# A change to a kernel

A Trainium2 kernel in raw Bass. Each change is traced through the code before it is run; then its result is given, and at the end why.

## The inputs

From the reference program:

~~~python
D_MODEL = 1024
BATCH = 1
SEQ = 128
DEPTH = 1
DEC_BATCH = 1
DEC_SEQ = 256
PAST_LEN = 128
GRID_W = 64
D_CONV = 512
CONV_W = 3
N_GLA_HEADS = 4
HEAD_DK = 128
HEAD_DV = 128
D_GLA_K = N_GLA_HEADS * HEAD_DK
D_GLA_V = N_GLA_HEADS * HEAD_DV
GLA_RANK = 16
GLA_GATE_NORM = 16.0
GLA_CHUNK = 64
N_EXPERTS = 64
TOP_K = 8
D_EXPERT = 256
D_SHARED = 256
ROUTED_SCALE = 2.5
EPS = 1e-6
SPLIT_SIZES = (D_CONV, D_CONV, D_CONV, D_GLA_K, D_GLA_K, D_GLA_V, D_GLA_V, GLA_RANK, GLA_RANK, D_MODEL, D_MODEL)
D_IN_PROJ = sum(SPLIT_SIZES)
kernel_name = "hybrid_diffusion_conv_gla_moe_step"
_drawn_inputs = setup_inputs
def setup_inputs(seed: int = 0) -> dict:
    key = jax.random.key(seed)
    ks = jax.random.split(key, 32)
    nrm = lambda i, shape, s: jax.random.normal(ks[i], shape, jnp.float32) * s
    L = DEPTH
    return {
        "x_prompt": nrm(0, (BATCH, SEQ, D_MODEL), 1.0),
        "x_sample": nrm(1, (DEC_BATCH, DEC_SEQ, D_MODEL), 1.0),
        "state_gla": nrm(2, (DEC_BATCH, DEPTH, 2, N_GLA_HEADS, HEAD_DK, HEAD_DV), 0.5),
        "c": nrm(3, (DEC_BATCH, D_MODEL), 1.0),
        "c_ctx": nrm(4, (D_MODEL,), 1.0),
        "w_mod": nrm(5, (L, D_MODEL, 6 * D_MODEL), 0.5 * D_MODEL ** -0.5),
        "b_mod": nrm(6, (L, 6 * D_MODEL), 0.02),
        "norm1_w": 1.0 + nrm(7, (L, D_MODEL), 0.02),
        "w_in": nrm(8, (L, D_MODEL, D_IN_PROJ), D_MODEL ** -0.5),
        "conv_w": nrm(9, (L, CONV_W, D_CONV), CONV_W ** -0.5),
        "conv_b": nrm(10, (L, D_CONV), 0.02),
        "w_decay": nrm(11, (L, 2, GLA_RANK, D_GLA_K), GLA_RANK ** -0.5),
        "b_decay": nrm(12, (L, 2, D_GLA_K), 0.1),
        "gla_norm_w": 1.0 + nrm(13, (L, N_GLA_HEADS, HEAD_DV), 0.02),
        "w_br_conv": nrm(14, (L, D_CONV, D_MODEL), D_CONV ** -0.5),
        "w_br_gla": nrm(15, (L, D_GLA_V, D_MODEL), D_GLA_V ** -0.5),
        "w_out": nrm(16, (L, D_MODEL, D_MODEL), D_MODEL ** -0.5),
        "norm2_w": 1.0 + nrm(17, (L, D_MODEL), 0.02),
        "w_router": nrm(18, (L, D_MODEL, N_EXPERTS), D_MODEL ** -0.5),
        "b_router": nrm(19, (L, N_EXPERTS), 0.01),
        "w_gate_e": nrm(20, (L, N_EXPERTS, D_MODEL, D_EXPERT), D_MODEL ** -0.5),
        "w_up_e": nrm(21, (L, N_EXPERTS, D_MODEL, D_EXPERT), D_MODEL ** -0.5),
        "w_down_e": nrm(22, (L, N_EXPERTS, D_EXPERT, D_MODEL), D_EXPERT ** -0.5),
        "w_gate_s": nrm(23, (L, D_MODEL, D_SHARED), D_MODEL ** -0.5),
        "w_up_s": nrm(24, (L, D_MODEL, D_SHARED), D_MODEL ** -0.5),
        "w_down_s": nrm(25, (L, D_SHARED, D_MODEL), D_SHARED ** -0.5),
        "final_norm_w": 1.0 + nrm(26, (D_MODEL,), 0.02),
    }
def setup_inputs(seed=0):
    import zlib
    import numpy as np
    out = dict(_drawn_inputs(seed))
    spreads = {}
    factors = {'state_gla': 7.984,
     'conv_b': 21.588,
     'gla_norm_w': 17.115,
     'final_norm_w': 21.423,
     'norm2_w': 4.194}
    for name, (base, spread) in spreads.items():
        noise = np.random.default_rng([zlib.crc32(name.encode()), seed]).standard_normal(out[name].shape)
        drawn = base * np.exp(spread * noise) if base else spread * noise
        out[name] = __import__('jax').numpy.asarray(drawn.astype(out[name].dtype))
    for name, factor in factors.items():
        out[name] = (out[name] * factor).astype(out[name].dtype)
    return out
~~~

## The kernel

This version passes the check below. Parts that the changes do not touch are left out, as marked.

~~~python
from contextlib import ExitStack
import concourse.bass as bass
from concourse import mybir
F32 = mybir.dt.float32
BF16 = mybir.dt.bfloat16
I32 = mybir.dt.int32
U8 = mybir.dt.uint8
ALU = mybir.AluOpType
ACT = mybir.ActivationFunctionType
AX = mybir.AxisListType
P = 128
D = 1024
KT = D // P
CTX = 128
LAT = 256
TOK = CTX + LAT
NT = TOK // P
SEQ_OF = [0, 1, 1]
ROWS = 128
GRID = 64
DC = 512
CT = DC // P
NH = 4
CHUNK = 64
NCH = TOK // CHUNK
RANK = 16
GATE_NORM = 16.0
NE = 64
TOPK = 8
DE = 256
ROUTED_SCALE = 2.5
EPS = 1e-6
CLAMP = 80.0 * GATE_NORM
C_U, C_GB, C_GC, C_Q, C_K, C_V, C_GO, C_LR = (512 * i for i in range(8))
C_GBC = C_LR + 2 * RANK
C_GBG = C_GBC + D
UNITS = 5
UNIT = 2048
NXS = 6
FAR = 8192.0
BIG, MIDDLE = 8, 24
def plan_quads():
    big = [[(r, 0, 128)] for r in range(BIG)]
    pairs = [[(BIG + i, 0, 96), (NE - 1 - i, 96, 32)] for i in range(MIDDLE - BIG)]
    half = (NE - MIDDLE - len(pairs)) // 2
    pairs += [[(MIDDLE + i, 0, 64), (NE - 1 - len(pairs) - i, 64, 64)] for i in range(half)]
    n = len(big) + len(pairs)
    return [big.pop(0) if -(-i * BIG // n) < -(-(i + 1) * BIG // n) else pairs.pop(0) for i in range(n)]
QUADS = plan_quads()
NQ = len(QUADS)
NARROW = NE - (MIDDLE - BIG)
SCAN = {0: [0, 1, 2, 3, 4, 5], 1: [1, 0, 5, 4, 3, 2]}
LAST = {0: CHUNK - 1, 1: 0}
MID = {0: CHUNK // 2 - 1, 1: CHUNK // 2}
def plan_units():
    units = [("mod", 0, k) for k in range(KT)]
    for name in ("u", "gc", "gb", "k", "q", "v", "go"):
        units += [(name, i) for i in range(2)]
    for name in ("gbc", "gbg"):
        units += [(name, i) for i in range(4)]
    for g in (1, 2):
        units += [("mod", g, k) for k in range(KT)]
    units += [("wbc", 0), ("wbg", 0), ("wbc", 1), ("wbg", 1)]
    units += [("wo", i) for i in range(4)]
    return units
def plan_jobs():
    jobs = [("mod", 0), ("modT",), ("cols",)]
    jobs += [("xT", k) for k in range(KT)]
    jobs += [("lr",)] + [("z", d, h) for d in range(2) for h in range(NH)]
    for name in ("u", "gc", "gb", "k", "q"):
        jobs += [(name, c) for c in range(CT)]
    jobs += [("v", t) for t in range(NT)]
    jobs += [("go", c) for c in range(CT)]
    jobs += [("kt", d, h) for d in range(2) for h in range(NH)]
    for h in range(NH):
        jobs += [("sc", d, h) for d in range(2)]
        jobs += [("up", d, h, i) for d in range(2) for i in range(2)]
        jobs += [("o", h)]
        if h:
            jobs += [("ss", h - 1)]
    jobs += [("ss", NH - 1)]
    jobs += [("gbc", n) for n in range(KT)] + [("gbg", n) for n in range(KT)]
    for g in (1, 2):
        jobs += [("mod", g)]
    jobs += [("bg1", s, i) for s in range(2) for i in range(2)]
    for n in range(KT):
        jobs += [("mc", n), ("mg", n)]
    jobs += [("out", i, t) for i in range(2) for t in range(NT)]
    jobs += [("bg2", s, i) for s in range(2) for i in range(2)]
    for s in range(2):
        for i in range(2):
            jobs += [("ba", s, i), ("bb", s, i)]
    jobs += [("h2T", k) for k in range(KT)]
    jobs += [("r", t) for t in range(NT)]
    jobs += [("sgu", 0), ("cnt",), ("ccol",)] + [("pos", t) for t in range(NT)]
    jobs += [("order",), ("sgu", 1), ("sgu", 2), ("ranks",)]
    jobs += [("shT", t) for t in range(NT)]
    jobs += [("sy", t, i) for t in range(NT) for i in range(2)]
    return jobs
def program(nc, x_prompt, x_sample, state_gla, c, c_ctx, w_mod, b_mod, norm1_w, w_in, conv_w, conv_b,
            w_decay, b_decay, gla_norm_w, w_br_conv, w_br_gla, w_out, norm2_w, w_router, b_router,
            w_gate_e, w_up_e, w_down_e, w_gate_s, w_up_s, w_down_s, final_norm_w,
            y_prompt, y_sample, new_state):
    units = plan_units()
    unit_at = {u: n for n, u in enumerate(units)}
    jobs = plan_jobs()
    bank_of = {j: n % 8 for n, j in enumerate(jobs)}
    turn_of = {j: n // 8 for n, j in enumerate(jobs)}
    h2_dram = nc.dram_tensor("h2_rows", [TOK, D], F32).ap()
    rows_dram = nc.dram_tensor("expert_rows", [TOK * TOPK, D], F32).ap()
    with ExitStack() as ctx:
        def sem(name):
            return ctx.enter_context(nc.semaphore(name))
        SIZE = 53200
        arena = ctx.enter_context(nc.sbuf_tensor("arena", [P, SIZE], F32))
        banks = [ctx.enter_context(nc.psum_tensor(f"bank{i}", [P, 512], F32)) for i in range(8)]
        top = [0]
        def take(n):
            a = top[0]
            top[0] += n
            assert top[0] <= SIZE, (top[0], SIZE)
            return a
        def at(a, *shape):
            n = 1
            for s in shape:
                n *= s
            v = arena[:, a:a + n]
            if len(shape) == 2:
                return v.rearrange("p (a b) -> p a b", b=shape[1])
            if len(shape) == 3:
                return v.rearrange("p (a b c) -> p a b c", b=shape[1], c=shape[2])
            if len(shape) == 4:
                return v.rearrange("p (a b c d) -> p a b c d", b=shape[1], c=shape[2], d=shape[3])
            return v
# ... lines 135 to 164 left out
        g_conv = at(a_fac, KT, TOK)
        g_gla = at(a_fac + 3072, KT, TOK)
# ... lines 167 to 188 left out
        def score_tile(n):
            return at(a_x + 3 * NE * n, NT, NE)
# ... lines 191 to 217 left out
        scond = at(take(16), 2, KT)
# ... lines 219 to 239 left out
        before = arena[:, take(64):top[0]].bitcast(BF16)
# ... lines 241 to 252 left out
        S = {n: sem(n) for n in sem_names}
# ... lines 254 to 256 left out
        def bank(job):
            return banks[bank_of[job]]
        def full(eng, job):
            eng.wait_ge(bank_full[bank_of[job]], turn_of[job] + 1)
        def drained(eng, job):
            eng.wait_ge(bank_free[bank_of[job]], turn_of[job] + 1)
        def free(ins, job):
            ins.then_inc(bank_free[bank_of[job]], 1)
        w_in0, w_mod0 = w_in[0], w_mod[0]
        w_in_col = {"u": C_U, "gb": C_GB, "gc": C_GC, "q": C_Q, "k": C_K, "v": C_V, "go": C_GO,
                    "gbc": C_GBC, "gbg": C_GBG}
        def last_job(u):
            if u[0] == "mod":
                return ("mod", u[1])
            if u[0] in ("wbc", "wbg"):
                return ("m" + u[0][2], 4 * u[1] + 3)
            if u[0] == "wo":
                return ("out", u[1] // 2, NT - 1)
            if u[0] == "v":
                return ("v", NT - 1)
            return (u[0], 2 * u[1] + 1)
        def unit_source(u):
            if u[0] == "mod":
                return w_mod0[:, u[1] * 2048:(u[1] + 1) * 2048].rearrange("(p k) n -> k p n", k=KT)[u[2]]
            if u[0] in ("wbc", "wbg"):
                w = (w_br_conv if u[0] == "wbc" else w_br_gla)[0]
                return w[:, u[1] * 512:(u[1] + 1) * 512].rearrange("(k p) n -> p k n", p=P)
            if u[0] == "wo":
                return w_out[0][:, u[1] * 256:(u[1] + 1) * 256].rearrange("(k p) n -> p k n", p=P)
            c0 = w_in_col[u[0]] + 256 * u[1]
            return w_in0[:, c0:c0 + 256].rearrange("(k p) n -> p k n", p=P)
        def unit_view(u):
            n = unit_at[u]
            v = ring[:, n % UNITS, :]
            if u[0] == "mod":
                return v
            if u[0] in ("wbc", "wbg"):
                return v.rearrange("p (k n) -> p k n", k=4)
            return v.rearrange("p (k n) -> p k n", k=KT)
# ... lines 296 to 299 left out
        X = []
# ... lines 301 to 309 left out
        def tiles(quad):
            if len(quad) == 1:
                return [(0, 128, quad[0][0])]
            step = 64 if quad[0][2] == 64 else 32
            return [(off + d, step, rank) for rank, off, width in quad for d in range(0, width, step)]
        def load_expert(eng, x, e, u):
            for n, w in enumerate((w_gate_e, w_up_e)):
                eng.dma_start(expert_w[:, u, UNIT * n:UNIT * n + UNIT],
                              w[0, bass.ds(e, 1)].rearrange("a (p k) f -> p (a k f)", p=P)).then_inc(x["w_gu"][u], 16)
            eng.dma_start(expert_w[:, u, 2 * UNIT:3 * UNIT],
                          w_down_e[0, bass.ds(e, 1)].rearrange("a (p k) n -> p (a k n)", p=P)).then_inc(x["w_dn"][u], 16)
        def spill(eng, body):
            eng.wait_ge(S["tokens_ready"], 1)
            most = eng.value_load(most_i[0:1, 0:1], min_val=0, max_val=TOK)
            for c in range(TOK // ROWS):
                with eng.If(most > ROWS * c):
                    body(eng, X[1], c)
        def pick(pool, b, s, e):
            return pool.tensor_copy(qv[:, b, s], vals[:, :, bass.ds(e, 1), :].rearrange("p t e v -> p t (e v)"))
        def mark(dve, b, s, off, width):
            return dve.tensor_tensor(onehot[:, b, :, off:off + width],
                                     iota1[:, 0:width].unsqueeze(1).to_broadcast([P, NT, width]),
                                     qv[:, b, s, :, 0:1].to_broadcast([P, NT, width]), ALU.is_equal)
        def table(pe, b, s, off, width):
            for t in range(NT):
                ins = pe.matmul(banks[7][off:off + width, 0:4], onehot[:, b, t, off:off + width], qv[:, b, s, t, :],
                                start=(t == 0), stop=(t == NT - 1))
            return ins
        def row_numbers(dve, b):
            dve.tensor_tensor(rows_i[:, b, :], banks[7][:, 1:3], far, ALU.add)
            return dve.tensor_copy(wt[:, b:b + 1], banks[7][:, 3:4])
        bound = {}
        def gather_rows(pool, x, g, b):
            pool.sem_inc(x["rows_seen"], 1)
            pool.indirect_dma_start(out=x_g[b], out_offset=None, in_=h2_dram,
                                    in_offset=bass.IndirectOffsetOnAxis(ap=rows_i[:, g, 0:1], axis=0),
                                    bounds_check=bound["gather"], oob_is_err=False).then_inc(x["gathered"][b], 16)
        def scatter_rows(pool, x, g, b):
            pool.sem_inc(x["rows_seen"], 1)
            pool.indirect_dma_start(out=rows_dram,
                                    out_offset=bass.IndirectOffsetOnAxis(ap=rows_i[:, g, 1:2], axis=0),
                                    in_=y_e[b], in_offset=None,
                                    bounds_check=bound["scatter"], oob_is_err=False).then_inc(x["scattered"][b], 16)
        def rows_to_features(pe, b):
            for k in range(KT):
                ins = pe.transpose(banks[k // 4][:, P * (k % 4):P * (k % 4) + P], x_g[b][:, P * k:P * k + P], ident)
            return ins
        def features_a(dve):
            return dve.tensor_copy(x_T[:, 0:4, :], banks[0].rearrange("p (k s) -> p k s", s=P))
        def features_b(act):
            return act.activation(x_T[:, 4:8, :], banks[1].rearrange("p (k s) -> p k s", s=P), ACT.Copy)
        def gate_up(pe, bank, parts):
            for k in range(KT):
                for off, width, u in parts:
                    w = expert_w[:, u, 0:2 * UNIT].rearrange("p (m k f) -> p m k f", m=2, f=DE)
                    ins = pe.matmul(bank[off:off + width, :], x_T[:, k, off:off + width], w[:, :, k, :],
                                    start=(k == 0), stop=(k == KT - 1))
            return ins
        def interleaved(a):
            return a.rearrange("s (p k) -> s p k", k=2)
        act_out = act_e.rearrange("s (k p) -> s p k", k=2)
        def silu(act, bank):
            return act.activation(act_out, interleaved(bank[:, 0:DE]), ACT.Silu)
        def silu_product(dve, bank):
            return dve.tensor_tensor(act_out, act_out, interleaved(bank[:, DE:2 * DE]), ALU.mult)
        def act_to_features(pe):
            for k in range(2):
                ins = pe.transpose(banks[4][:, P * k:P * k + P], act_e[:, P * k:P * k + P], ident)
            return ins
        def act_features(act):
            return act.activation(actT_e, banks[4][:, 0:DE], ACT.Copy)
        def down(pe, parts):
            for k in range(2):
                for i in range(2):
                    for off, width, u in parts:
                        w = expert_w[:, u, 2 * UNIT:3 * UNIT].rearrange("p (k n) -> p k n", k=2)
                        ins = pe.matmul(banks[5 + i][off:off + width, :], actT_e[:, P * k + off:P * k + off + width],
                                        w[:, k, 512 * i:512 * i + 512], start=(k == 0), stop=(k == 1))
            return ins
        def weighted_a(dve, b, g):
            return dve.tensor_scalar(y_e[b][:, 0:512], banks[5][:, :], wt[:, g:g + 1], None, ALU.mult)
        def weighted_b(act, b, g):
            return act.activation(y_e[b][:, 512:1024], banks[6][:, :], ACT.Copy, scale=wt[:, g:g + 1])
        def sp_experts(sp, x):
            sp.wait_ge(S["order_ready"], 1)
            for j, (i, rank) in enumerate(experts):
                e = sp.value_load(order_i[0:1, rank:rank + 1], min_val=0, max_val=NE - 1)
                if j == 4:
                    full(sp, ("sy", NT - 1, 1))
                if j >= NXS:
                    sp.wait_ge(x["y_done"], experts[j - NXS][0] + 1)
                load_expert(sp, x, e, j % NXS)
        def pool_experts(pool):
# ... lines 403 to 407 left out
            def prepare(i):
                if i >= 2:
                    pool.wait_ge(x["tab_done"], i - 1)
                for s, (rank, off, width) in enumerate(QUADS[i]):
                    e = pool.value_load(order_i[0:1, rank:rank + 1], min_val=0, max_val=NE - 1)
                    ins = pick(pool, i % 2, s, e)
                ins.then_inc(x["picked"], 1)
            def gather(i):
                if i >= 2:
                    pool.wait_ge(x["xtr_done"], i - 1)
                pool.wait_ge(x["rows_ready"], i + 1)
                gather_rows(pool, x, i % 4, i % 2)
            def scatter(i):
                pool.wait_ge(x["y_a"], i + 1)
                pool.wait_ge(x["y_b"], i + 1)
                scatter_rows(pool, x, i % 4, i % 2)
# ... lines 424 to 435 left out
            for b in range(2):
                pool.wait_ge(x["scattered"][b], 16 * (NQ // 2))
            spill(pool, pool_spill)
            pool.sem_inc(S["moe_done"], 1)
        def pe_experts(pe, x):
            def look_up(i):
                pe.wait_ge(x["onehot_done"], i + 1)
                if i:
                    pe.wait_ge(x["rows_ready"], i)
                for s, (rank, off, width) in enumerate(QUADS[i]):
                    ins = table(pe, i % 2, s, off, width)
                ins.then_inc(x["tab_done"], 1)
            def transpose_x(i):
                pe.wait_ge(x["gathered"][i % 2], 16 * (i // 2 + 1))
                if i:
                    pe.wait_ge(x["xT_a"], i)
                    pe.wait_ge(x["xT_b"], i)
                rows_to_features(pe, i % 2).then_inc(x["xtr_done"], 1)
# ... lines 454 to 480 left out
        def act_experts(act, x):
            def x_half(i):
                act.wait_ge(x["xtr_done"], i + 1)
                if i:
                    act.wait_ge(x["gu_done"], i)
                features_b(act).then_inc(x["xT_b"], 1)
            x_half(0)
            for i in range(NQ):
# ... lines 489 to 500 left out
                if i >= 2:
                    act.wait_ge(x["scattered"][i % 2], 16 * (i // 2))
                weighted_b(act, i % 2, i % 4).then_inc(x["y_b"], 1)
        def dve_experts(dve, x):
            def one_hot(i):
                dve.wait_ge(x["picked"], i + 1)
                if i >= 2:
                    dve.wait_ge(x["tab_done"], i - 1)
                for s, (rank, off, width) in enumerate(QUADS[i]):
                    ins = mark(dve, i % 2, s, off, width)
                ins.then_inc(x["onehot_done"], 1)
            def numbers(i):
                dve.wait_ge(x["tab_done"], i + 1)
                if i >= 4:
                    dve.wait_ge(x["scattered"][i % 2], 16 * (i // 2 - 1))
                row_numbers(dve, i % 4).then_inc(x["rows_ready"], 1)
            def x_half(i):
                dve.wait_ge(x["xtr_done"], i + 1)
                if i:
                    dve.wait_ge(x["gu_done"], i)
                features_a(dve).then_inc(x["xT_a"], 1)
# ... lines 522 to 526 left out
            for i in range(NQ):
# ... lines 528 to 536 left out
                if i >= 2:
                    dve.wait_ge(x["scattered"][i % 2], 16 * (i // 2))
                weighted_a(dve, i % 2, i % 4).then_inc(x["y_a"], 1)
        def sp_spill(sp, x, c):
            if c == 0:
                sp.wait_ge(spill_ready, 1)
            with sp.Fori(0, NE) as e:
                n = e + NE * c
                sp.wait_ge(x["y_done"], n + 1)
                load_expert(sp, x, e, 0)
        def pool_spill(pool, x, c):
            if c == 0:
                pool.sem_inc(spill_ready, 1)
            with pool.Fori(0, NE) as e:
# ... lines 551 to 557 left out
                scatter_rows(pool, x, 0, 0)
                pool.wait_ge(x["scattered"][0], 16 * n + 16)
        def pe_spill(pe, x, c):
            if c == 0:
# ... lines 562 to 579 left out
        def act_spill(act, x, c):
            with act.Fori(0, NE) as e:
                n = e + NE * c
                act.wait_ge(x["xtr_done"], n + 1)
                features_b(act).then_inc(x["xT_b"], 1)
                act.wait_ge(x["gu_done"], n + 1)
                silu(act, banks[2]).then_inc(x["sil_done"], 1)
                act.wait_ge(x["actp_done"], n + 1)
                act_features(act).then_inc(x["actT_done"], 1)
                act.wait_ge(x["y_done"], n + 2)
                weighted_b(act, 0, 0).then_inc(x["y_b"], 1)
# ... lines 591 to 611 left out
        def vector_part_a(dve, link):
# ... lines 613 to 636 left out
            dve.wait_ge(S["mod_b_in"], 16 * 8)
            def mod_bias(g):
                job = ("mod", g)
                full(dve, job)
                for q in range(4):
                    r = slice(32 * q, 32 * q + 2)
                    ins = dve.tensor_tensor(mod_rows[r, g, :], bank(job)[r, :], mod_rows[r, g, :], ALU.add)
                free(ins, job)
                drained(dve, job)
# ... lines 646 to 688 left out
            def chunks(f, d):
                return f[:, d].rearrange("p h (c t) -> p (h c) t", t=CHUNK)
# ... lines 691 to 705 left out
            def rows_of(a):
                return (a[:, 0:CTX], a[:, CTX + 2:].rearrange("p (r t) -> p r t", t=GRID + 2)[:, :, 0:GRID])
            for n in range(CT):
                job = ("gc", n)
                full(dve, job)
                drained(dve, ("u", n))
# ... lines 712 to 717 left out
                drained(dve, job)
            for n in range(CT):
                line = gated_u[:, n, :]
                w = conv_rows - 2
                link(dve.tensor_scalar(conv_acc[:, 0:w], line[:, 1:w + 1], cols[:, 20 + n:21 + n], cols[:, 28 + n:29 + n],
                                       ALU.mult, ALU.add))
                for tap, off in ((0, 0), (2, 2)):
                    link(dve.scalar_tensor_tensor(out=conv_acc[:, 0:w], in0=line[:, off:off + w],
                                                  scalar=cols[:, 16 + 4 * tap + n:17 + 4 * tap + n],
                                                  in1=conv_acc[:, 0:w], op0=ALU.mult, op1=ALU.add))
                drained(dve, ("gb", n))
                ctx_row, lat_rows = rows_of(conv_acc)
                dve.tensor_tensor(y_conv[:, n, 0:CTX], ctx_row, gb_sb[:, n, 0:CTX], ALU.mult)
                link(dve.tensor_tensor(y_conv[:, n, CTX:TOK].rearrange("p (r t) -> p r t", t=GRID), lat_rows,
                                       gb_sb[:, n, CTX:TOK].rearrange("p (r t) -> p r t", t=GRID), ALU.mult))
            dve.sem_inc(S["conv_done"], 1)
            for d in range(2):
                for n, f in enumerate((tail_f, key_f, qry_f, cum)):
                    dve.wait_ge(S["exp_ready"], 4 * d + n + 1)
                    src, job = (kT, ("k", NH - 1)) if n < 2 else (qT, ("q", NH - 1))
                    drained(dve, job)
                    dve.tensor_tensor(f[:, d], f[:, d], src, ALU.mult).then_inc(S["fac_ready"], 1)
            dve.wait_ge(S["state_in"], 16)
            def norms(h):
                job = ("ss", h)
                full(dve, job)
                ins = dve.tensor_scalar(rms_o[:, h, :], bank(job)[:, 0:TOK], 1.0 / P, EPS, ALU.mult, ALU.add)
                free(ins, job)
                drained(dve, job)
            for h in range(NH):
                for d in range(2):
                    job = ("sc", d, h)
# ... lines 750 to 760 left out
                    def step(out, old, n):
                        return dve.scalar_tensor_tensor(out=out, in0=old, scalar=decay[n], in1=up[n],
                                                        op0=ALU.mult, op1=ALU.add)
# ... lines 764 to 771 left out
                dve.wait_ge(S["sq_ready"], h + 1)
                drained(dve, ("go", h))
                ins = dve.scalar_tensor_tensor(out=y_gla[:, h, :], in0=bank(job)[:, 0:TOK], scalar=cols[:, 32 + h:33 + h],
                                               in1=y_gla[:, h, :], op0=ALU.mult, op1=ALU.mult)
                free(ins, job)
                drained(dve, job)
                if h:
                    norms(h - 1)
            dve.sem_inc(S["state_done"], 1)
            norms(NH - 1)
            dve.sem_inc(S["ro_ready"], 1)
            dve.wait_ge(S["sqrt_ready"], 1)
            link(dve.reciprocal(rms_o, rms_o))
            link(dve.tensor_tensor(y_gla, y_gla, rms_o, ALU.mult))
            dve.sem_inc(S["gla_ready"], 1)
            mod_bias(1)
            mod_bias(2)
            dve.wait_ge(S["norm2_in"], 16 * 4)
            for q in range(2):
                r = slice(32 * q, 32 * q + 2)
                link(dve.scalar_tensor_tensor(out=mod_rows[r, 2, :], in0=mod_rows[r, 2, :], scalar=1.0,
                                              in1=norm2_rows[r, :], op0=ALU.add, op1=ALU.mult))
            dve.sem_inc(S["mod_ready"], 1)
            for n in range(KT):
                job = ("mc", n)
                full(dve, job)
                drained(dve, ("gbc", n))
                ins = dve.tensor_tensor(merged[:, n, :], bank(job)[:, 0:TOK], g_conv[:, n, :], ALU.mult)
                free(ins, job)
                job = ("mg", n)
                full(dve, job)
                drained(dve, ("gbg", n))
                ins = dve.tensor_tensor(g_gla[:, n, :], bank(job)[:, 0:TOK], g_gla[:, n, :], ALU.mult)
                free(ins, job)
                drained(dve, job)
                link(dve.tensor_tensor(merged[:, n, :], merged[:, n, :], g_gla[:, n, :], ALU.add))
            dve.sem_inc(S["merged_ready"], 1)
            dve.wait_ge(S["x_again_in"], 32)
# ... lines 810 to 833 left out
                    def by_k(a):
                        return a.rearrange("s (p k) -> s p k", k=KT)
                    def h2_part(t):
                        return h2[:, t, :].rearrange("s (k p) -> s p k", k=KT)[:, 64 * i:64 * i + 64, :]
# ... lines 838 to 959 left out
        def _(sp):
            for n, u in enumerate(units):
                if n >= UNITS:
                    old = units[n - UNITS]
                    if old[0] == "mod" and old[2] < KT - 1:
                        sp.wait_ge(S["mod_unit_used"], (KT - 1) * old[1] + old[2] + 1)
                    else:
                        full(sp, last_job(old))
                sp.dma_start(unit_view(u), unit_source(u)).then_inc(unit_in[n % UNITS], 16)
            sp.wait_ge(S["state_done"], 1)
            sp.dma_start(new_state[0, 0].rearrange("w h k v -> k (w h) v"), new_st).then_inc(S["out_done"], 16)
# ... lines 971 to 985 left out
            for t in range(NT):
                sp.wait_ge(S["final_ready"], t + 1)
                dst = y_prompt[0] if t == 0 else y_sample[0, P * (t - 1):P * t, :]
                sp.dma_start(dst, x1[:, t, :]).then_inc(S["out_done"], 16)
            sp.wait_ge(S["out_done"], 16 * 4)
        @block.gpsimd
        def _(pool):
            count = [0]
            def link(ins):
                count[0] += 1
                ins.then_inc(S["pool_chain"], 1)
                pool.wait_ge(S["pool_chain"], count[0])
# ... lines 998 to 1026 left out
        def _(act):
            count = [0]
            def link(ins):
                count[0] += 1
                ins.then_inc(S["act_chain"], 1)
                act.wait_ge(S["act_chain"], count[0])
            act.dma_start(scond[:, 0, :], c_ctx.rearrange("(p k) -> p k", k=KT)).then_inc(S["small_in"], 16)
            act.dma_start(scond[:, 1, :], c.rearrange("b (p k) -> (b p) k", k=KT)).then_inc(S["small_in"], 16)
            act.dma_start(xn[:, 0, :], x_prompt[0]).then_inc(S["x_in"], 16)
            act.dma_start(xn[:, 1:3, :], x_sample[0].rearrange("(t p) d -> p t d", p=P)).then_inc(S["x_in"], 16)
# ... lines 1037 to 1091 left out
            act.wait_ge(S["conv_done"], 1)
            for name, dst, scale in (("k", kT, 1.0), ("q", qT, float(P) ** -0.5)):
                for n in range(CT):
                    full(act, (name, n))
                    free(act.activation(dst[:, n, :], bank((name, n))[:, 0:TOK], ACT.Copy, scale=scale), (name, n))
            for t in range(NT):
                full(act, ("v", t))
                free(act.activation(v_sb[:, t, :], bank(("v", t))[:, :], ACT.Copy), ("v", t))
            for n in range(CT):
                full(act, ("go", n))
                free(act.activation(y_gla[:, n, :], bank(("go", n))[:, 0:TOK], ACT.Silu), ("go", n))
            for d in range(2):
                for h in range(NH):
                    full(act, ("kt", d, h))
                    free(act.activation(k_tail[:, d, h, :], bank(("kt", d, h))[:, 0:TOK], ACT.Copy), ("kt", d, h))
            for h in range(NH):
                full(act, ("o", h))
                if h >= 2:
                    act.wait_ge(bank_full[bank_of[("ss", h - 2)]], turn_of[("ss", h - 2)] + 1)
                act.activation(squares[:, h % 2, :], bank(("o", h))[:, 0:TOK], ACT.Square).then_inc(S["sq_ready"], 1)
            act.wait_ge(S["ro_ready"], 1)
            act.activation(rms_o, rms_o, ACT.Sqrt).then_inc(S["sqrt_ready"], 1)
            for name, dst in (("gbc", g_conv), ("gbg", g_gla)):
                for n in range(KT):
                    full(act, (name, n))
                    free(act.activation(dst[:, n, :], bank((name, n))[:, 0:TOK], ACT.Sigmoid), (name, n))
            act.dma_start(x1[:, 0, :], x_prompt[0]).then_inc(S["x_again_in"], 16)
            act.dma_start(x1[:, 1:3, :], x_sample[0].rearrange("(t p) d -> p t d", p=P)).then_inc(S["x_again_in"], 16)
            for q in range(2):
                for s in range(2):
                    r = 32 * q + s
                    act.dma_start(norm2_rows[r:r + 1, :], norm2_w[:, 512 * q:512 * q + 512]).then_inc(S["norm2_in"], 16)
            for s in range(2):
                for i in range(2):
                    full(act, ("bg1", s, i))
                    free(act.activation(g1_rows[:, s, 512 * i:512 * i + 512], bank(("bg1", s, i))[:, :], ACT.Copy),
                         ("bg1", s, i))
            for t in range(NT):
                act.wait_ge(S["x1_ready"], NT + t + 1)
                link(act.activation(junk, x1[:, t, :], ACT.Square,
                                    accum_out=stat[:, 8 + t:9 + t]))
            act.sem_inc(S["x1_sq"], 1)
# ... lines 1134 to 1145 left out
            for t in range(NT):
                job = ("r", t)
                full(act, job)
                free(act.activation(scores[:, t, :], bank(job)[:, 0:NE], ACT.Sigmoid), job)
            for t in range(NT):
                full(act, ("sgu", t))
# ... lines 1152 to 1168 left out
        def _(pe):
            used = [0]
            def arrived(u):
                n = unit_at[u]
                pe.wait_ge(unit_in[n % UNITS], 16 * (n // UNITS + 1))
            def start(job):
                if turn_of[job]:
                    pe.wait_ge(bank_free[bank_of[job]], turn_of[job])
                return bank(job)
            def finish(ins, job):
                ins.then_inc(bank_full[bank_of[job]], 1)
            def modulation(g):
                job = ("mod", g)
                ps = start(job)
                for k in range(KT):
                    u = ("mod", g, k)
                    arrived(u)
                    for q in range(4):
                        ins = pe.matmul(ps[32 * q:32 * q + 2, :], scond[:, :, k], unit_view(u)[:, 512 * q:512 * q + 512],
                                        start=(k == 0), stop=(k == KT - 1))
                    if k == KT - 1:
                        finish(ins, job)
                    else:
                        ins.then_inc(S["mod_unit_used"], 1)
            def project(name, ncols):
                for n in range(ncols):
                    job, u = (name, n), (name, n // 2)
                    ps = start(job)
                    arrived(u)
                    w = unit_view(u)
                    for k in range(KT):
                        ins = pe.matmul(ps[:, 0:TOK], w[:, k, P * (n % 2):P * (n % 2) + P], hT[:, k, :],
                                        start=(k == 0), stop=(k == KT - 1))
                    finish(ins, job)
            pe.wait_ge(S["cond_ready"], 1)
            modulation(0)
            pe.wait_ge(S["consts"], 1)
            pe.wait_ge(S["mod_ready"], 1)
            job = ("modT",)
            ps = start(job)
            for b in range(4):
                ins = pe.transpose(ps[:, P * b:P * b + P], mod_rows[:, 0, P * b:P * b + P], ident)
            finish(ins, job)
            job = ("cols",)
            ps = start(job)
            pe.wait_ge(S["small_in"], 16 * 8)
            finish(pe.transpose(ps[:, 0:44], rows_in[0:44, :], ident[0:44, 0:44]), job)
            pe.wait_ge(S["xn_ready"], 1)
            for k in range(KT):
                job = ("xT", k)
                ps = start(job)
                for t in range(NT):
                    ins = pe.transpose(ps[:, P * t:P * t + P], xn[:, t, P * k:P * k + P], ident)
                finish(ins, job)
            job = ("lr",)
            ps = start(job)
            pe.wait_ge(S["lr_in"], 16)
            for k in range(KT):
                drained(pe, ("xT", k))
                ins = pe.matmul(ps[0:32, 0:TOK], lrw[:, k, :], hT[:, k, :], start=(k == 0), stop=(k == KT - 1))
            finish(ins, job)
            drained(pe, ("lr",))
            pe.wait_ge(S["wd_in"], 32)
            for d in range(2):
                for h in range(NH):
                    job = ("z", d, h)
                    ps = start(job)
                    finish(pe.matmul(ps[:, 0:TOK], wd[0:32, d, P * h:P * h + P], lrT[0:32, :], start=True, stop=True), job)
            for name in ("u", "gc", "gb", "k", "q"):
                project(name, CT)
            for t in range(NT):
                job = ("v", t)
                ps = start(job)
                for i in range(2):
                    arrived(("v", i))
                    w = unit_view(("v", i))
                    for k in range(KT):
                        ins = pe.matmul(ps[:, 256 * i:256 * i + 256], hT[:, k, P * t:P * t + P], w[:, k, :],
                                        start=(k == 0), stop=(k == KT - 1))
                finish(ins, job)
            project("go", CT)
            for d in range(2):
                for h in range(NH):
                    job = ("kt", d, h)
                    ps = start(job)
                    pe.wait_ge(S["fac_ready"], 4 * d + 1)
                    for t in range(NT):
                        ins = pe.transpose(ps[:, P * t:P * t + P], tail_f[:, d, h, P * t:P * t + P], ident)
                    finish(ins, job)
            pe.wait_ge(S["fac_ready"], 8)
            pe.wait_ge(S["state_in"], 16)
            drained(pe, ("v", NT - 1))
            def sums(h):
                job = ("ss", h)
                ps = start(job)
                pe.wait_ge(S["sq_ready"], h + 1)
                finish(pe.matmul(ps[:, 0:TOK], ones, squares[:, h % 2, :], start=True, stop=True), job)
            for h in range(NH):
                for d in range(2):
                    job = ("sc", d, h)
                    ps = start(job)
                    for t in range(NT):
                        ins = pe.matmul(ps[:, P * t:P * t + P], key_f[:, d, h, P * t:P * t + P],
                                        qry_f[:, d, h, P * t:P * t + P], start=True, stop=True)
                    finish(ins, job)
                for d in range(2):
                    drained(pe, ("kt", d, h))
# ... lines 1276 to 1286 left out
                for d in range(2):
                    drained(pe, ("sc", d, h))
                    for t in range(NT):
                        pe.matmul(ps[:, P * t:P * t + P], v_sb[:, t, P * h:P * h + P],
                                  masked[:, h % 2, d, P * t:P * t + P],
                                  start=(d == 0 and t == 0), stop=False, skip_group_check=True)
                for d in range(2):
                    for i in range(2):
# ... lines 1295 to 1297 left out
                    starts = [(scan[1], states[:, w, 0, :]), (scan[2], state0[:, w, :]), (scan[3], states[:, w, 1, :]),
                              (scan[4], states[:, w, 2, :]), (scan[5], states[:, w, 3, :])]
                    for n, (ch, st) in enumerate(starts):
                        ins = pe.matmul(ps[:, CHUNK * ch:CHUNK * ch + CHUNK], st,
                                        cum[:, d, h, CHUNK * ch:CHUNK * ch + CHUNK],
                                        start=False, stop=(d == 1 and n == 4), skip_group_check=True)
                finish(ins, job)
                if h:
                    sums(h - 1)
            sums(NH - 1)
            project("gbc", KT)
            project("gbg", KT)
            for g in (1, 2):
                modulation(g)
            pe.wait_ge(S["mod_ready"], 2)
            for s in range(2):
                for i in range(2):
                    job = ("bg1", s, i)
                    ps = start(job)
                    finish(pe.matmul(ps[:, :], sel[32 * i:32 * i + 2, s, :], mod_rows[32 * i:32 * i + 2, 1, :],
                                     start=True, stop=True), job)
            pe.wait_ge(S["gla_ready"], 1)
            for n in range(KT):
                for name, y in (("c", y_conv), ("g", y_gla)):
                    job, u = ("m" + name, n), ("wb" + name, n // 4)
                    ps = start(job)
                    arrived(u)
                    w = unit_view(u)
                    for k in range(CT):
                        ins = pe.matmul(ps[:, 0:TOK], w[:, k, P * (n % 4):P * (n % 4) + P], y[:, k, :],
                                        start=(k == 0), stop=(k == CT - 1))
                    finish(ins, job)
            pe.wait_ge(S["merged_ready"], 1)
            for i in range(2):
# ... lines 1332 to 1374 left out
            def shared_gate_up(t):
                job = ("sgu", t)
                ps = start(job)
                for k in range(KT):
                    ins = pe.matmul(ps[:, :], hT[:, k, P * t:P * t + P],
                                    shared_w[:, 0:2, DE * k:DE * k + DE], start=(k == 0), stop=(k == KT - 1))
                finish(ins, job)
# ... lines 1382 to 1431 left out
        def _(dve):
            count = [0]
            def link(ins):
                count[0] += 1
                ins.then_inc(S["dve_chain"], 1)
                dve.wait_ge(S["dve_chain"], count[0])
            vector_part_a(dve, link)
            vector_part_b(dve, link)
_INS = ["x_prompt", "x_sample", "state_gla", "c", "c_ctx", "w_mod", "b_mod", "norm1_w", "w_in", "conv_w", "conv_b",
        "w_decay", "b_decay", "gla_norm_w", "w_br_conv", "w_br_gla", "w_out", "norm2_w", "w_router", "b_router",
        "w_gate_e", "w_up_e", "w_down_e", "w_gate_s", "w_up_s", "w_down_s", "final_norm_w"]
_OUTS = [((1, CTX, D), "float32"), ((1, LAT, D), "float32"), ((1, 1, 2, NH, P, P), "float32")]
def kernel(**inputs):
# ... lines 1445 to 1450 left out
    for name in _INS:
        a = _np.ascontiguousarray(inputs[name])
        arrays[f"in_{name}_dram"] = a
        args.append(nc.dram_tensor(f"in_{name}_dram", a.shape, _mybir.dt.from_np(a.dtype), kind="ExternalInput").ap())
    for i, (shape, dtype) in enumerate(_OUTS):
        dt = _mybir.dt.from_np(_np.dtype(dtype))
        args.append(nc.dram_tensor(f"out_{i}_dram", shape, dt, kind="ExternalOutput").ap())
# ... lines 1458 to 1461 left out
~~~

## The check

Each version is built for the chip and then run in the instruction-level simulator with its race detector on. The run must end, and the outputs must be finite and agree with the reference within bounds. A version can fail by a data race, a semaphore race, a deadlock, NaN or inf, wrong values, a read of memory that it has not written, or a refusal by the build. The simulator fills memory that was never written with NaN and refuses most reads of bytes that still belong to an earlier tile.

## Change 1, to the kernel above

~~~diff
--- before.py
+++ after.py
@@ -349,7 +349,7 @@
             pool.indirect_dma_start(out=rows_dram,
                                     out_offset=bass.IndirectOffsetOnAxis(ap=rows_i[:, g, 1:2], axis=0),
                                     in_=y_e[b], in_offset=None,
-                                    bounds_check=bound["scatter"], oob_is_err=False).then_inc(x["scattered"][b], 16)
+                                    bounds_check=bound["scatter"], oob_is_err=False, compute_op=ALU.add).then_inc(x["scattered"][b], 16)
         def rows_to_features(pe, b):
             for k in range(KT):
                 ins = pe.transpose(banks[k // 4][:, P * (k % 4):P * (k % 4) + P], x_g[b][:, P * k:P * k + P], ident)
~~~

### Trace

1. The diff has one hunk, in `scatter_rows`. The indirect DMA from `y_e[b]` to `rows_dram` gains `compute_op=ALU.add`. It touches the DRAM tensor `expert_rows` of shape [3072, 1024] in F32 (`TOK * TOPK` = 384 * 8), the index column `rows_i[:, g, 1:2]`, and the semaphore `x["scattered"][b]`, whose increment stays 16. Callers are `scatter(i)` in `pool_experts` and the spill loop in `pool_spill`.

2. Legality of the operand: is an accumulating DMA allowed on this queue? The call is `pool.indirect_dma_start`, so it is issued from GpSimd. The Trainium skill's DMA page ties accumulation during a DMA to the software descriptor path, which is GpSimd, and it speaks of indirect scatter with accumulate-add. Source `y_e[b]` is written by `weighted_a` and `weighted_b` as slices of 512 columns. The destination is F32, and the arena is F32, so no cast is visible. Nothing in this shape calls for a refusal.

3. Semaphores: does the count change? `.then_inc(x["scattered"][b], 16)` is the same. With `QUADS` = 8 big + 16 pairs + half pairs, half = (64 - 24 - 16) // 2 = 12, NQ = 36. The final wait is `16 * (NQ // 2)` = 288 per buffer, with 18 scatters on each. For i = 0, b = 0 reaches 16; for i = 17, b = 1 reaches 144; for i = 35, b = 1 reaches 288. These agree.

4. What does the destination hold before the first scatter? A plain scatter overwrites each row. An accumulating one reads the row, adds `y_e`, and writes the sum, so the old bytes now matter. The declaration is `rows_dram = nc.dram_tensor("expert_rows", [TOK * TOPK, D], F32).ap()`, with no kind and no initial value. It is internal scratch, not one of `_INS`.

5. Who writes `rows_dram` under that name before the first scatter? Among printed lines, the name appears in its declaration and in `scatter_rows` only. No printed memset or DMA zeroes it. The combine that reads it lies in left-out lines, as does part of `pool_experts`. Could a left-out line zero it? The passing code uses overwriting scatters, under which each of the 3072 rows is addressed by one token-slot pair; 3072 rows of 4 KiB are 12 MiB, and zeroing them would serve nothing there. The left-out lines cannot be quoted, but the printed design leaves no purpose for a prior fill.

6. First trip by hand: i = 0, g = 0, b = 0. `pool.wait_ge(x["y_a"], 1)` and `pool.wait_ge(x["y_b"], 1)` pass, and the scatter goes out for up to 128 slots. Indices come from `row_numbers`: `rows_i[:, b, :]` = banks[7][:, 1:3] + `far`. Slots without a token appear to be pushed past `bound["scatter"]` and dropped by `oob_is_err=False`; `far`'s definition is left out. A valid slot reads its row in `expert_rows`. Under the stated check, memory never written holds NaN, so NaN + y = NaN is written back, or the read itself is refused.

7. Is it certain that a valid slot exists? TOP_K = 8 over 384 tokens yields 3072 assignments, and rank 0 is the busiest expert, having at least 3072 / 64 = 48 tokens. The first quad: for i = 0, n = 36, -(-0 // 36) = 0 and -(-8 // 36) = 1, so 0 < 1 selects `big.pop(0)`, which is rank 0. So the first scatter reads at least 48 unwritten rows on every schedule.

8. Does the add also bring a race? Two scatters in flight, b = 0 and b = 1, could overlap. The Trainium skill warns that any accumulating DMA beside another access of the same bytes can lose writes. Each (token, choice) pair has its own row, and experts differ between quads, so valid rows are disjoint. Duplicate rows within a single DMA are excluded likewise, while out-of-bound indices write nothing. The spill path writes rows only if `most > ROWS * c`, and X[1] is a second pass over all experts. Should the spill body run for c = 0, as `most > 0` hints (the real trigger depends on how `most_i` is set, left out), rows might perhaps be added twice, which the left-out lines would have to show; that comes after the first scatter in any case.

9. How does the failure appear? Two forms are candidates: NaN carried into the combine and the outputs, or a refusal for reading unwritten memory. The check says the simulator fills never-written memory with NaN; its refusal is stated for bytes that still belong to an earlier tile, and `expert_rows` is a DRAM tensor of its own with no earlier owner. So the accumulate reads NaN, stores NaN, and the first thing met is a non-finite value in DRAM and then in the outputs. A wrong finite sum would require stale finite bytes there, which the fill rules out.

10. Weighing: operand, engine, counts and ordering close. The unfilled destination is certain on every schedule from the first scatter. The forecast is a failure by NaN, with an explicit report of uninitialised memory as the nearest alternative.

Verdict before the run: it produces NaN or inf (chance of passing: 4 in 100).

### Result

The version produced NaN or inf.

~~~text
NonfiniteError: expert_rows has 1048576 nan elements, 100%
~~~

## Trying a fix

Steps 4 to 6 found it: nothing gives `expert_rows` a value before the add. The message's 1048576 NaN elements equal 1024 rows of 1024, one third of the tensor, likely one token tile's read. Step 8's spill overlap, if there is one, might add rows twice, so spill keeps overwriting.

~~~diff
--- before.py
+++ after.py
@@ -252,4 +252,6 @@
                      "x1_sq x1_sqrt h2_ready h2_out").split()
         S = {n: sem(n) for n in sem_names}
+        zeros_made = sem("zeros_made")
+        rows_zeroed = sem("rows_zeroed")
         unit_in = [sem(f"unit_in{i}") for i in range(UNITS)]
         bank_full = [sem(f"bank_full{i}") for i in range(8)]
@@ -345,10 +347,10 @@
                                     in_offset=bass.IndirectOffsetOnAxis(ap=rows_i[:, g, 0:1], axis=0),
                                     bounds_check=bound["gather"], oob_is_err=False).then_inc(x["gathered"][b], 16)
-        def scatter_rows(pool, x, g, b):
+        def scatter_rows(pool, x, g, b, **combine):
             pool.sem_inc(x["rows_seen"], 1)
             pool.indirect_dma_start(out=rows_dram,
                                     out_offset=bass.IndirectOffsetOnAxis(ap=rows_i[:, g, 1:2], axis=0),
                                     in_=y_e[b], in_offset=None,
-                                    bounds_check=bound["scatter"], oob_is_err=False, compute_op=ALU.add).then_inc(x["scattered"][b], 16)
+                                    bounds_check=bound["scatter"], oob_is_err=False, **combine).then_inc(x["scattered"][b], 16)
         def rows_to_features(pe, b):
             for k in range(KT):
@@ -421,5 +423,5 @@
                 pool.wait_ge(x["y_a"], i + 1)
                 pool.wait_ge(x["y_b"], i + 1)
-                scatter_rows(pool, x, i % 4, i % 2)
+                scatter_rows(pool, x, i % 4, i % 2, compute_op=ALU.add)
             prepare(0)
             prepare(1)
@@ -1112,4 +1114,12 @@
             act.wait_ge(S["ro_ready"], 1)
             act.activation(rms_o, rms_o, ACT.Sqrt).then_inc(S["sqrt_ready"], 1)
+            full(act, ("gbc", 0))
+            for n in range(KT):
+                act.activation(g_conv[:, n, :], bank(("gbc", 0))[:, 0:TOK], ACT.Copy, scale=0.0).then_inc(zeros_made, 1)
+            act.wait_ge(zeros_made, KT)
+            for n in range(TOPK):
+                act.dma_start(rows_dram[TOK * n:TOK * n + TOK, :].rearrange("(p r) d -> p (r d)", p=P),
+                              at(a_fac, KT * TOK)).then_inc(rows_zeroed, 16)
+            act.wait_ge(rows_zeroed, 16 * TOPK)
             for name, dst in (("gbc", g_conv), ("gbg", g_gla)):
                 for n in range(KT):
~~~

Eight DMAs of 384 rows put zeros in all 3072 rows before `g_conv` takes its sigmoids. The Activation engine waits for 128 and only later raises `y_b`, which every main scatter awaits. No arena space is added, only two semaphores. The risks are an unseen user of the `g_conv` bytes, and overlapping accumulating scatters that the race detector may judge differently. Existing sigmoid writes already need those bytes free, so passing is likely. Chance of passing: 83 in 100.

The patched version passed the check.

The pass bears out that zeroing all 3072 rows first cures the fault (not run on a chip). The patch also makes the spill scatters overwrite, and no run separates the two differences: had the spill run, its scatters would by themselves have replaced the rows they name. The main scatters still add. The spill scatters give the add up, and that the spill would add rows twice is a guess at left-out lines that no run tested alone. "Existing sigmoid writes already need those bytes free" holds per column: column n waits for job ("gbc", n), while the zeros wait only for job 0.

## Why change 1 failed

The deciding rule is the Trainium skill's DMA page: an accumulating DMA reads its destination, and a scatter with accumulate-add leaves the initial value plus the addend. Before the change, the overwriting scatter made the old contents irrelevant. A chip would be harmed too (not run): leftover DRAM contents would be added to the expert rows.

The trace in hindsight. Steps 4 and 6 decided it. The recounts hold: NQ = 8 + 16 + 12 = 36, 18 scatters per buffer, a final wait of 288, 3072 rows in 12 MiB, an average of 48 tokens per expert.

Step 5 rested on unseen lines for the absence of a fill; the 100% NaN result settles that for the 1024 rows it counts. Step 7 took rank 0 as the busiest expert, though the ordering code is left out. Step 9's choice of NaN over a refusal is confirmed. Step 8's spill double-add is a guess that neither result tests: the patched version leaves the add out of the spill scatters, so a repeat there would rewrite a row, not double it.

To carry over. When a plain scatter into scratch DRAM becomes an accumulate, look for the write that gives every row the accumulate names its starting value, here zero, before the first one; an overwriting scatter needs no such write for the rows it names.
